# A change to a kernel

A Trainium2 kernel in raw Bass. Each change is traced through the code before it is run; then its result is given, and at the end why.

## The inputs

From the reference program:

~~~python
D_MODEL = 1024
BATCH = 1
SEQ = 256
DEPTH = 2
DEC_BATCH = 8
DEC_SEQ = 4
PAST_LEN = 1024
PAGE_SIZE = 128
C_CONV = 512
CONV_W = 31
N_HEADS = 8
N_KV = 2
HG = N_HEADS // N_KV
HEAD_DIM = 64
CMP_LEN = 32
CMP_STRIDE = 16
CMP_HID = 64
SLC_BLK = 64
N_SEL = 16
WINDOW = 512
ROPE_THETA = 10000.0
WIN_QBLK = 128
SLC_QBLK = 64
D_FF = ((-(-8 * D_MODEL // 3) + 255) // 256) * 256
ALPHA = (2.0 * DEPTH) ** 0.25
BETA = (8.0 * DEPTH) ** -0.25
LN_EPS = 1e-5
MASK_VALUE = -1e30
FORCE_SCORE = 1e4
KV_W = N_KV * HEAD_DIM
SPLIT_SIZES = (C_CONV, C_CONV, N_HEADS * HEAD_DIM, KV_W, KV_W, KV_W, KV_W, KV_W, KV_W, 3 * N_HEADS, D_MODEL, D_MODEL)
D_IN = sum(SPLIT_SIZES)
SCALE = HEAD_DIM ** -0.5
kernel_name = 'hybrid_conformer_nsa_decode_step'
~~~

The reference program's inputs, by name, type and shape:

~~~text
x_prompt: float32 [1, 256, 1024]
x_sample: float32 [8, 4, 1024]
cache_cmp_k: float32 [2, 80, 128, 2, 64]
cache_cmp_v: float32 [2, 80, 128, 2, 64]
cache_slc_k: float32 [2, 80, 128, 2, 64]
cache_slc_v: float32 [2, 80, 128, 2, 64]
state_win_k: float32 [2, 8, 512, 2, 64]
state_win_v: float32 [2, 8, 512, 2, 64]
state_conv: float32 [2, 8, 30, 512]
page_table: int32 [8, 8]
w_in: float32 [2, 1024, 4376]
cmp_pe_k: float32 [2, 32, 64]
cmp_w1_k: float32 [2, 32, 64, 64]
cmp_w2_k: float32 [2, 64, 64]
cmp_pe_v: float32 [2, 32, 64]
cmp_w1_v: float32 [2, 32, 64, 64]
cmp_w2_v: float32 [2, 64, 64]
conv_w: float32 [2, 31, 512]
conv_b: float32 [2, 512]
conv_ln_g: float32 [2, 512]
conv_ln_b: float32 [2, 512]
w_conv_out: float32 [2, 512, 1024]
w_attn_out: float32 [2, 512, 1024]
w_o: float32 [2, 1024, 1024]
ln1_g: float32 [2, 1024]
ln1_b: float32 [2, 1024]
w_gate: float32 [2, 1024, 2816]
w_up: float32 [2, 1024, 2816]
w_down: float32 [2, 2816, 1024]
ln2_g: float32 [2, 1024]
ln2_b: float32 [2, 1024]
~~~

## The kernel

This version passes the check below. Parts that the changes do not touch are left out, as marked.

~~~python
from contextlib import ExitStack
import numpy as np
import concourse.bass as bass
from concourse import mybir
F32 = mybir.dt.float32
F32R = mybir.dt.float32r
I32 = mybir.dt.int32
ALU = mybir.AluOpType
ACT = mybir.ActivationFunctionType
AX = mybir.AxisListType.X
P = 128
DEPTH, D_MODEL, SEQ, DEC_B, DEC_T = 2, 1024, 256, 8, 4
TOK = SEQ + DEC_B * DEC_T
NEW = DEC_B * DEC_T
PAST, PAGE, POOL = 1024, 128, 80
C_CONV, CONV_W = 512, 31
N_HEADS, N_KV, HD = 8, 2, 64
HG = N_HEADS // N_KV
CMP_LEN, STRIDE, SLC_BLK, WINDOW = 32, 16, 64, 512
D_FF = 2816
ALPHA = (2.0 * DEPTH) ** 0.25
EPS = 1e-5
SCALE = HD ** -0.5
MASKED = -1e30
GELU_C = 0.7978845608028654
KD = D_MODEL // P
KC = C_CONV // P
KF = D_FF // P
NCMP_P = (SEQ - CMP_LEN) // STRIDE + 1
NCMP_S = (PAST + DEC_T - CMP_LEN) // STRIDE + 1
PAGES = PAST // PAGE
HALF = SEQ // P
TAIL = CONV_W - 1
CH_IN = 8 + 6 + 4 + 16
CH_MIX = KD
CH_WO = KD
CH_GU = 2 * KF
CH_DOWN = KF
CHUNKS = CH_IN + CH_MIX + CH_WO + CH_GU + CH_DOWN
O_MIX = CH_IN
O_WO = O_MIX + 2 * KD
O_GU = O_WO + KD
O_DOWN = O_GU + 2 * KF
OUTS = O_DOWN + KD
SLOTS = 3
PAIRS = 3
AHEAD = SLOTS + PAIRS
SPLIT = CH_IN + CH_GU
EARLY = 18
LEAD = EARLY + PAIRS
PG_SLOTS = 3
SMALL = {}
_at = 0
for _n, _w in [("conv_w", KC * CONV_W), ("conv_b", KC), ("cg", KC), ("cb", KC), ("g1", KD), ("b1", KD), ("g2", KD),
               ("b2", KD), ("nsa", KD * 24), ("pek", 16), ("pev", 16)]:
    SMALL[_n] = slice(_at, _at + _w)
    _at += _w
N_SMALL = _at
CONST = {}
_at = 0
for _n, _w in [("ident", P), ("turn", P), ("mean_d", P), ("mean_c", P), ("group", P), ("cos", TOK), ("sin", TOK),
               ("causal", 2 * P), ("cmp_mask", HALF * 16), ("seen", HALF), ("new_mask", 2 * NEW), ("win_mask", 4),
               ("head", 8), ("spread", 2 * P), ("own_kv", 2), ("block", 14), ("masked", 14)]:
    CONST[_n] = slice(_at, _at + _w)
    _at += _w
N_CONST = _at
JOBS = [("g", 0)] + [("u", n) for n in range(4)] + [("g", 1)] + [("u", n) for n in range(4, 8)]
C_WIN, C_NW, C_CMP, C_NS, C_SLC, C_END = 0, 512, 544, 608, 640, 1664
def make_constants():
# ... lines 70 to 80 left out
    pos = np.concatenate([np.arange(SEQ), np.tile(PAST + np.arange(DEC_T), DEC_B)]).astype(np.float32)
# ... lines 82 to 105 left out
def decoder_kernel(nc, xT, consts, page_table, weights, small, w1, w2, cmp_pages, slc_pages, win, past_u,
                   yT, kv_out, p_conv_out, s_conv_out, win_out):
    with ExitStack() as ctx:
        def tile(name, *free):
            return ctx.enter_context(nc.sbuf_tensor(name, [P] + list(free), F32))
        class Signal:
            def __init__(self, name, per_layer, unit=1, ahead=True):
                self.ahead = ahead
                self.sem, self.per_layer, self.unit, self.name = ctx.enter_context(nc.semaphore(name)), per_layer, unit, name
                self.count = 0
            def __call__(self, layer, k):
                assert (-self.per_layer if self.ahead else 0) < k <= self.per_layer, (self.name, k)
                return self.sem, layer * (self.per_layer * self.unit) + (self.per_layer * self.ahead + k) * self.unit
            def up(self, instruction):
                self.count += 1
                instruction.then_inc(self.sem, self.unit)
                return self.count
            def begin(self, eng):
                eng.sem_inc(self.sem, self.per_layer * self.unit)
            def end(self):
                assert self.count == self.per_layer, (self.name, self.count, self.per_layer)
        x_hi = ctx.enter_context(nc.sbuf_tensor("x_hi", [P, KD, TOK], F32R))
        x_lo = ctx.enter_context(nc.sbuf_tensor("x_lo", [P, KD, TOK], F32R))
# ... lines 129 to 131 left out
        gate_a = hid[:, 0:KD * TOK].rearrange("p (k t) -> p k t", k=KD)
# ... lines 133 to 135 left out
        resv = res[:, :].rearrange("p (k t) -> p k t", k=KD)
# ... lines 137 to 144 left out
        nsa_hi = ctx.enter_context(nc.sbuf_tensor("nsa_hi", [P, KD, 24], F32R))
        nsa_lo = ctx.enter_context(nc.sbuf_tensor("nsa_lo", [P, KD, 24], F32R))
# ... lines 147 to 152 left out
        KCR, VCR, VSL, VWI, KSL, KWI = range(6)
# ... lines 154 to 181 left out
        w_hi = ctx.enter_context(nc.sbuf_tensor("w_hi", [P, PAIRS, 8, P], F32R))
        w_lo = ctx.enter_context(nc.sbuf_tensor("w_lo", [P, PAIRS, 8, P], F32R))
# ... lines 184 to 186 left out
        table = ctx.enter_context(nc.sbuf_tensor("table", [1, DEC_B * PAGES], I32))
        bank = [ctx.enter_context(nc.psum_tensor("proj%d" % i, [P, 512], F32)) for i in range(2)]
        ps_s = ctx.enter_context(nc.psum_tensor("ps_s", [P, 2, 512], F32))
        ps_w = ctx.enter_context(nc.psum_tensor("ps_w", [P, 512], F32))
        ps_t = ctx.enter_context(nc.psum_tensor("ps_t", [P, 2, 512], F32))
        ps_o = ctx.enter_context(nc.psum_tensor("ps_o", [P, 512], F32))
# ... lines 193 to 196 left out
        def k(name):
            return cst[:, CONST[name]]
        def s(name):
            return sm[:, SMALL[name]]
# ... lines 201 to 204 left out
        def slot_loads(slot, total_, slots):
            return len(range(slot, total_, slots))
# ... lines 207 to 213 left out
        win_stored = Signal("win_stored", 2, 16)
        out_done = Signal("out_done", OUTS)
        down_used = Signal("down_used", CH_DOWN - sum((8 * m + 8) % KF == 0 for m in range(CH_DOWN)))
        gates_done = Signal("gates_done", 1)
# ... lines 218 to 227 left out
        gs_done = Signal("gs_done", 2)
        gsum_done = Signal("gsum_done", 2)
        gt_done = Signal("gt_done", 2)
        gpv_done = Signal("gpv_done", 2)
        us_done = Signal("us_done", 8)
        ut_done = Signal("ut_done", 8)
        upv_done = Signal("upv_done", 8)
        out_read = [Signal("out_read%d" % i, OUTS // 2) for i in range(2)]
        ACT_ORDER, DVE_ORDER, POOL_ORDER = 256, 512, 64
        act_order = Signal("act_order", ACT_ORDER)
        gates_act = Signal("gates_act", 1)
        gates_read = Signal("gates_read", 1)
        xc_ready = Signal("xc_ready", 1)
        hi_ready = Signal("hi_ready", SPLIT)
        bias_half = Signal("bias_half", 1)
        x_hi_ready = Signal("x_hi_ready", 2 * KD)
        v_ready = Signal("v_ready", 2)
        h1_ready = Signal("h1_ready", 5)
        hsq_ready = Signal("hsq_ready", 5)
        hth_ready = Signal("hth_ready", 5)
        cmp_ready = Signal("cmp_ready", 5)
        squared = Signal("squared", 10)
        sd_ready = Signal("sd_ready", 3)
        swish_ready = Signal("swish_ready", 1)
        gexp1 = Signal("gexp1", 2)
        gwin_ready = Signal("gwin_ready", 2)
        gexp2 = Signal("gexp2", 2)
        gpt_act = Signal("gpt_act", 2)
        uexp = Signal("uexp", 8)
        upt_ready = Signal("upt_ready", 8)
        ax_ready = Signal("ax_ready", 2)
        x_ready = Signal("x_ready", 2 * KD)
        ffn_tanh = Signal("ffn_tanh", KF)
        dve_order = Signal("dve_order", DVE_ORDER)
        conv_ready = Signal("conv_ready", 1)
        roped = Signal("roped", 6)
        qs_ready = Signal("qs_ready", 1)
        hs_ready = Signal("hs_ready", 5)
        hin_ready = Signal("hin_ready", 5)
        hg_ready = Signal("hg_ready", 5)
        centered = Signal("centered", 10)
        normed = Signal("normed", 10)
        nsa_ready = Signal("nsa_ready", 1)
        bias_ready = Signal("bias_ready", 1)
        x_lo_ready = Signal("x_lo_ready", 2 * KD)
        x_sum = Signal("x_sum", 1)
        pool_order = Signal("pool_order", POOL_ORDER)
        lo_ready = Signal("lo_ready", SPLIT)
        conv_s_ready = Signal("conv_s_ready", 1)
        conv_act = Signal("conv_act", 1)
        spread_read = Signal("spread_read", 1)
        gneg1 = Signal("gneg1", 2)
        gimp = Signal("gimp", 2)
        gneg2 = Signal("gneg2", 2)
        gp_ready = Signal("gp_ready", 2)
        gpt_dve = Signal("gpt_dve", 2)
        gcopy_ready = Signal("gcopy_ready", 2)
        go_ready = Signal("go_ready", 2)
        us_read = Signal("us_read", 8)
        uneg = Signal("uneg", 8)
        up_ready = Signal("up_ready", 8)
        uo_ready = Signal("uo_ready", 8)
        mixed_ready = Signal("mixed_ready", KD)
        x_in = ctx.enter_context(nc.semaphore("x_in"))
        first_hi = ctx.enter_context(nc.semaphore("first_hi"))
        first_lo = ctx.enter_context(nc.semaphore("first_lo"))
        const_in = ctx.enter_context(nc.semaphore("const_in"))
        table_in = ctx.enter_context(nc.semaphore("table_in"))
        zeroed = ctx.enter_context(nc.semaphore("zeroed"))
        carrier_pe = ctx.enter_context(nc.semaphore("carrier_pe"))
        carrier_sp = ctx.enter_context(nc.semaphore("carrier_sp"))
        y_stored = ctx.enter_context(nc.semaphore("y_stored"))
        def last_out(j):
            if j < CH_IN:
                return j
            j -= CH_IN
            if j < CH_MIX:
                return O_MIX + 2 * j + 1
            j -= CH_MIX
            if j < CH_WO:
                return O_WO + j
            j -= CH_WO
            if j < CH_GU:
                return O_GU + j
            j -= CH_GU
            return O_DOWN + (8 * j + 7) // KF
        def before(i, total_, slots):
            if i >= slots:
                return i - slots, 0
            return max(range(i, total_, slots)), 1
        def split_of(j):
            if j < CH_IN:
                return j
            j -= CH_IN + CH_MIX + CH_WO
            return CH_IN + j if 0 <= j < CH_GU else None
        def last_use(j):
            n = j - (CHUNKS - CH_DOWN)
            if n < 0 or (8 * n + 8) % KF == 0:
                return out_done, last_out(j) + 1
            return down_used, n + 1 - sum((8 * m + 8) % KF == 0 for m in range(n))
        SPLIT_CHUNKS = [j for j in range(CHUNKS) if split_of(j) is not None]
        def page_user(i):
            return (h_done, i + 1) if i < 4 else (gpv_done, (i - 4) // 2 + 1)
        def layers(eng):
            return eng.Fori(0, DEPTH)
        block = ctx.enter_context(nc.Block())
        @block.sync
        def _(sp):
            for sig in chunk_in + [small_in]:
                sig.begin(sp)
            sp.dma_start(resv, xT).then_inc(x_in, 16)
            sp.dma_start(table[:], page_table).then_inc(table_in, 16)
            sp.wait_ge(table_in, 16)
            def wait_alone(sem, value):
                sp.wait_ge(sem, value)
                sp.sem_inc(carrier_sp, 1)
            def load_chunk(layer, j):
                slot = j % SLOTS
                user, back = before(j, CHUNKS, SLOTS)
                if split_of(user) is None:
                    signal, n = last_use(user)
                    sp.wait_ge(*signal(layer, n - back * signal.per_layer))
                else:
                    sp.wait_ge(*lo_ready(layer, split_of(user) + 1 - back * SPLIT))
                chunk_in[slot].up(sp.dma_start(wch[:, slot], weights[bass.ds(layer, 1), j].rearrange(
                    "a p (k n) -> p (a k) n", k=8)))
            def load_pages(layer, i, first=0, n=2 * PAGES):
                slot = i % PG_SLOTS
                if first == 0:
                    user, back = before(i, 8, PG_SLOTS)
                    sig, count = page_user(user)
                    wait_alone(*sig(layer, count - back * sig.per_layer))
                source = cmp_pages if i < 4 else slc_pages
                def load_page(j):
                    page = sp.value_load(table[0:1, bass.ds((i % 4) * 2 * PAGES + j, 1)], min_val=0, max_val=POOL - 1)
                    sp.dma_start(pg[:, slot, bass.ds(j, 1)], source[bass.ds(layer, 1), bass.ds(page, 1)].rearrange(
                        "a b p n -> p (a b) n")).then_inc(pages_in[slot].sem, 16)
                if n < 4:
# ... lines 366 to 371 left out
            def load_window(layer, gr):
                wait_alone(*gpv_done(layer, gr))
                wait_alone(*win_stored(layer, gr))
                win_in.up(sp.dma_start(wn[:], win[bass.ds(layer, 1), 4 * gr:4 * gr + 4].rearrange("a b p n -> p (a b) n")))
            def load_past(layer):
                wait_alone(*conv_s_ready(layer, 0))
                wait_alone(*conv_stored(layer, 0))
                past_in.up(sp.dma_start(u_s[:], past_u[bass.ds(layer, 1)].rearrange("a p c b t -> p (a c) b t")))
# ... lines 380 to 396 left out
            def body(layer, more):
                for j in range(LEAD, CHUNKS):
# ... lines 399 to 405 left out
                    if 0 <= n < 4:
                        load_pages(layer, 7, 4 * n, 4)
                    n = j - (CHUNKS - CH_DOWN - CH_GU) - 1
                    if more and 0 <= n < 6 * PAGES:
                        load_pages(layer + 1, n // (2 * PAGES), n % (2 * PAGES), 1)
# ... lines 411 to 418 left out
            sp.wait_ge(*x_ready(DEPTH - 1, 2 * KD))
            sp.dma_start(yT, resv).then_inc(y_stored, 16)
            sp.wait_ge(y_stored, 16)
            sp.wait_ge(*kv_stored(DEPTH - 1, 1))
# ... lines 423 to 425 left out
        def _(pool):
# ... lines 427 to 437 left out
            def low_part(layer, n):
                j = SPLIT_CHUNKS[n]
                pool.wait_ge(*hi_ready(layer, n + 1))
                raw = wch[:, j % SLOTS].rearrange("p k n -> p (k n)")
                hi = w_hi[:, n % PAIRS].rearrange("p k n -> p (k n)")
                lo = w_lo[:, n % PAIRS].rearrange("p k n -> p (k n)")
                lo_ready.up(nc.gpsimd.tensor_tensor(lo, raw, hi.bitcast(F32), ALU.subtract))
            with layers(pool) as layer:
                for n in range(18 + PAIRS):
                    low_part(layer, n)
                pool.wait_ge(*out_read[1](layer, KC))
                pool.wait_ge(*small_in(layer, 3))
                out = conv[:, :, SEQ:TOK].rearrange("p c (b t) -> p c b t", b=DEC_B)
                def tap_weight(w):
                    return w.unsqueeze(2).unsqueeze(3).broadcast_to([P, KC, DEC_B, DEC_T])
                def do(i):
                    pool.wait_ge(*pool_order(layer, pool_order.up(i)))
# ... lines 455 to 459 left out
                conv_s_ready.up(nc.gpsimd.tensor_tensor(out, out, tap_weight(s("conv_b")), ALU.add))
                for n in range(18 + PAIRS, SPLIT):
                    low_part(layer, n)
                pool.sem_inc(pool_order.sem, POOL_ORDER - pool_order.count)
# ... lines 464 to 467 left out
        def _(pe):
            mm = nc.tensor.matmul
            for sig in (out_done, down_used, gates_turned, gout_turned, gates_done, turned, v_turned, bias_done, h_done, w2_done, stat_done, spread_done, gm_done, gs_done,
                        gsum_done, gt_done, gpv_done, us_done, ut_done, upv_done):
                sig.begin(pe)
            pe.wait_ge(first_lo, KD)
            state = {"out": 0}
            def weight(layer, j):
                slot = j % SLOTS
                pe.wait_ge(*chunk_in[slot](layer, j // SLOTS + 1))
                return wch[:, slot]
            def start_out(layer, o):
                assert o == state["out"]
                state["out"] += 1
                pe.wait_ge(*out_read[o % 2](layer, o // 2))
                return bank[o % 2][:, 0:TOK]
            def project(layer, o, j, moving):
                ps = start_out(layer, o)
                w = weight(layer, j)
                for kb in range(8):
                    last = mm(ps, w[:, kb], moving(kb), start=kb == 0, stop=kb == 7)
                out_done.up(last)
            def project_x(layer, o, j, first):
                ps = start_out(layer, o)
                n = split_of(j)
                pe.wait_ge(*lo_ready(layer, n + 1))
                hi, lo = w_hi[:, n % PAIRS], w_lo[:, n % PAIRS]
                for kb in range(KD):
                    if first is not None:
                        pe.wait_ge(*x_lo_ready(layer, first + kb + 1))
                    mm(ps, hi[:, kb], x_hi[:, kb], start=kb == 0, stop=False)
                    mm(ps, lo[:, kb], x_hi[:, kb], start=False, stop=False)
                    last = mm(ps, hi[:, kb], x_lo[:, kb], start=False, stop=kb == KD - 1)
                out_done.up(last)
            def branch_out(layer, n):
                src = conv if n < KD else attn
                ps = start_out(layer, O_MIX + n)
                w = weight(layer, CH_IN + n // 2)
                for kb in range(4):
                    last = mm(ps, w[:, 4 * (n % 2) + kb], src[:, kb], start=kb == 0, stop=kb == 3)
                out_done.up(last)
            def fill(layer):
                o = state["out"]
                if o < CH_IN:
                    project_x(layer, o, o, None)
                else:
                    if o == O_MIX:
                        pe.wait_ge(*conv_act(layer, 1))
                    branch_out(layer, o - O_MIX)
            def statistics(layer, n, source, mean, ready):
                ps = stat_ps[stat_done.count]
                for kb in range(n):
                    ready(kb)
                    last = mm(ps, mean, source[:, kb], start=kb == 0, stop=kb == n - 1)
                stat_done.up(last)
            def compress(layer, i):
# ... lines 524 to 529 left out
                else:
# ... lines 531 to 535 left out
                    else:
                        pe.wait_ge(*hs_ready(layer, i - 1))
                    ps = (ps_t[:, 0], ps_w)[i % 2]
                    for c in range(2):
                        for sp_ in range(8):
                            moving = pg[:, slot, :, c * P + sp_ * 16:c * P + sp_ * 16 + 16]
                            last = mm(ps[:, 256 * c:256 * c + 256], w1_sb[:, c, sp_], moving, start=sp_ == 0, stop=sp_ == 7)
                h_done.up(last)
            def second(layer, i):
# ... lines 545 to 577 left out
            def unit_probs(u):
                base = (u % 2) * 1056
                return res[:, base:base + 1024].rearrange("p (a n) -> p a n", a=4), res[:, base + 1024:base + 1056]
# ... lines 581 to 593 left out
            def unit_values(layer, u):
                t = u % HALF
                pe.wait_ge(*upt_ready(layer, u + 1))
                mm(ps_o[:, 0:P], vp_cmp[0:32], sq[0:32, 1024:1024 + P], start=True, stop=False, skip_group_check=True)
                for g in range(2):
                    for br in range(2):
                        for kt in range(t + 1):
                            at = ((2 * g + br) * 2 + kt) * P
                            last = mm(ps_o[64 * g:64 * g + 64, 0:P], v_tok[:, br, kt, 64 * g:64 * g + 64], sq[:, at:at + P],
                                      start=False, stop=br == 1 and kt == t, skip_group_check=True)
                upv_done.up(last)
            def pages_of(gr, b):
                return (4 + 2 * gr + b // 2) % PG_SLOTS, (b % 2) * PAGES
# ... lines 607 to 631 left out
            def group_sum(layer, gr):
                pe.wait_ge(*gimp(layer, gr + 1))
                if gr == 0:
                    pe.wait_ge(*spread_read(layer, 1))
                gsum_done.up(mm(ps_g[:, 0:14], k("group"), imp[:, 1, 0:14], start=True, stop=True))
            def group_transpose(layer, gr):
                pe.wait_ge(*gp_ready(layer, gr + 1))
                for i in range(8):
                    pe.transpose(ps_s[:, i // 4, (i % 4) * P:(i % 4) * P + P], res[:, C_SLC + i * P:C_SLC + i * P + P], k("ident"))
                for j in range(4):
                    pe.transpose(ps_w[:, j * P:j * P + P], res[:, C_WIN + j:C_WIN + WINDOW:4], k("ident"))
                gt_done.up(pe.transpose(ps_m[:, 0:P], res[:, C_NW:C_NW + P], k("ident")))
# ... lines 644 to 659 left out
            def group_turn(layer, gr):
                pe.wait_ge(*gcopy_ready(layer, gr + 1))
                gout_turned.up(pe.transpose(ps_o[:, P:2 * P], group_rows, k("ident")))
            with layers(pe) as layer:
# ... lines 664 to 717 left out
                pe.wait_ge(*roped(layer, 6))
                statistics(layer, KC, conv, k("mean_c"), lambda kb: None)
                second(layer, 4)
                fill(layer)
                statistics(layer, KC, sqv, k("mean_c"), lambda kb: pe.wait_ge(*squared(layer, kb // 2 + 1)))
                pe.wait_ge(*centered(layer, 2))
                for gr in range(2):
# ... lines 725 to 733 left out
                    fill(layer)
                    if kind == "u" and n % 4 == 0:
                        group_turn(layer, n // 4)
                    steps[kind][1](layer, n)
                    if at + 1 < len(JOBS):
                        next_kind, m = JOBS[at + 1]
                        steps[next_kind][0](layer, m)
                    fill(layer)
                    steps[kind][2](layer, n)
                pe.wait_ge(*uo_ready(layer, 8))
                for n in range(KD):
                    branch_out(layer, KD + n)
                for which in range(2):
                    if which == 0:
                        for n in range(KD):
                            def mixed(kb, n=n):
                                if n == 0:
                                    pe.wait_ge(*mixed_ready(layer, kb + 1))
                                return gate_a[:, kb]
                            project(layer, O_WO + n, CH_IN + CH_MIX + n, mixed)
                        first = O_WO
                    else:
                        for n in range(2 * KF):
                            project_x(layer, O_GU + n, CH_IN + CH_MIX + CH_WO + n, 0 if n == 0 else None)
                        for n in range(KD):
                            ps = start_out(layer, O_DOWN + n)
                            if n == 0:
                                pe.wait_ge(*out_read[1](layer, O_DOWN // 2))
                            for kb in range(KF):
                                blk = n * KF + kb
                                w = weight(layer, CHUNKS - CH_DOWN + blk // 8) if blk % 8 == 0 or kb == 0 else w
                                last = mm(ps, w[:, blk % 8], hidv[:, kb], start=kb == 0, stop=kb == KF - 1)
                                if blk % 8 == 7 and kb < KF - 1:
                                    down_used.up(last)
                            out_done.up(last)
                        first = O_DOWN
                    def summed(kb):
                        pe.wait_ge(*out_read[(first + kb) % 2](layer, (first + kb) // 2 + 1))
                    statistics(layer, KD, resv, k("mean_d"), summed)
                    statistics(layer, KD, sqv, k("mean_d"), lambda kb: pe.wait_ge(*squared(layer, 3 + 4 * which + kb // 2)))
            for sig in (out_done, down_used, gates_turned, gout_turned, gates_done, turned, v_turned, bias_done, h_done, w2_done, stat_done, spread_done, gm_done, gs_done,
                        gsum_done, gt_done, gpv_done, us_done, ut_done, upv_done):
                sig.end()
        @block.scalar
        def _(act):
            owned = (act_order, gates_act, hi_ready, bias_half, x_hi_ready, gates_read, xc_ready, v_ready, h1_ready, hsq_ready, hth_ready, cmp_ready, squared, sd_ready,
                     swish_ready, gexp1, gwin_ready, gexp2, gpt_act, uexp, upt_ready, ax_ready, x_ready, ffn_tanh)
            for sig in owned + (out_read[0], out_read[1], kv_stored, conv_stored, win_stored):
# ... lines 782 to 784 left out
            for c in range(KD):
                nc.scalar.activation(x_hi[:, c], resv[:, c], ACT.Copy).then_inc(first_hi, 1)
            def high_part(layer, n):
                if n >= SPLIT:
                    return
                user, back = before(n, SPLIT, PAIRS)
                j = SPLIT_CHUNKS[n]
                act.wait_ge(*chunk_in[j % SLOTS](layer, j // SLOTS + 1))
                act.wait_ge(*out_done(layer, last_out(SPLIT_CHUNKS[user]) + 1 - back * OUTS))
                hi_ready.up(nc.scalar.activation(w_hi[:, n % PAIRS].rearrange("p k n -> p (k n)"),
                                                 wch[:, j % SLOTS].rearrange("p k n -> p (k n)"), ACT.Copy))
            def do(out, in_, func, sig=None, wait=True, **kw):
                i = nc.scalar.activation(out, in_, func, **kw)
                sig = sig or act_order
                n = sig.up(i)
                if wait:
                    act.wait_ge(*sig(now["layer"], n))
            def read_out(o, out, func, wait=False, **kw):
                act.wait_ge(*out_done(now["layer"], o + 1))
                i = nc.scalar.activation(out, bank[o % 2][:, 0:TOK], func, **kw)
                i.then_inc(out_read[o % 2].sem, 1)
            def h1_copy(layer, i):
                act.wait_ge(*h_done(layer, i + 1))
                act.wait_ge(*hs_ready(layer, i - 1))
                if i == 4:
                    do(h1[0:64, 0].rearrange("e a b c n -> e (a b c n)")[:, 0:64], ps_w[64:128, 0:64], ACT.Copy, h1_ready)
                    return
                ps = (ps_t[:, 0], ps_w)[i % 2]
                for g in range(2):
                    src = ps[64:128, :].rearrange("e (c m n) -> e c m n", c=2, n=16)[:, :, :, 8 * g:8 * g + 8]
                    dst = h1[0:64, i % 2, :, g, :, 0:64].rearrange("e c b (j n) -> e c b j n", n=8)
                    src = src.rearrange("e c (b j) n -> e c b j n", b=2)
                    for c in range(2):
                        do(dst[:, c], src[:, c], ACT.Copy, h1_ready if g and c else None, wait=g and c)
            def gelu_act(layer, i):
                n = 64 if i == 4 else 512
                hsf = hs[0:64].rearrange("e a b c n -> e (a b c n)")[:, 0:n]
                gf = gel[0:64].rearrange("e a b c n -> e (a b c n)")[:, 0:n]
                act.wait_ge(*hs_ready(layer, i + 1))
                do(gf, hsf, ACT.Square, hsq_ready)
                act.wait_ge(*hin_ready(layer, i + 1))
                do(gf, gf, ACT.Tanh, hth_ready, scale=GELU_C)
            def second_out(layer, i):
                act.wait_ge(*w2_done(layer, i + 1))
                if i == 4:
                    act.wait_ge(*us_done(layer, 0))
                    act.wait_ge(*upv_done(layer, 0))
                    for g in range(2):
                        do(kp_cmp[64 * g:64 * g + 64, 16 * g:16 * g + 16], ps_o[64 * g:64 * g + 64, 0:16], ACT.Copy, scale=0.5, wait=False)
                    do(vp_cmp[0:32].rearrange("p (g d) -> p g d", g=2)[:, 0], ps_o[0:32, 64:128], ACT.Copy,
                       scale=k("own_kv")[0:32, 0:1])
# ... lines 836 to 839 left out
                b = 2 * i
                do(k_cmp[:, b:b + 2], ps_o[:, 0:P].rearrange("p (b n) -> p b n", b=2), ACT.Copy, scale=0.5, wait=False)
                v = ps_o[0:64, P:3 * P].rearrange("p (b n) -> p b n", b=2)
                do(v_misc[32:64, b:b + 2], v[0:32], ACT.Copy, scale=0.5, wait=False)
                do(v_misc[64:95, b:b + 2], v[32:63], ACT.Copy, cmp_ready, scale=0.5)
            def norm_sd_squares(layer, which, source, n):
                for part in range(n // 2):
                    cols = slice(2 * part * TOK, 2 * (part + 1) * TOK)
                    act.wait_ge(*centered(layer, (4 * which - 2 if which else 0) + part + 1))
                    do(sq[:, cols], source[:, cols], ACT.Square, squared, wait=False)
            def norm_sd_root(layer, which):
                act.wait_ge(*stat_done(layer, 2 * which + 2))
                do(rstd, stat_ps[2 * which + 1], ACT.Sqrt, sd_ready, bias=eps[:, 0:1])
            def unit_act(layer, u, part):
# ... lines 854 to 863 left out
                else:
# ... lines 865 to 870 left out
                    dst = sq[:, 0:1024].rearrange("p (a n) -> p a n", a=4)[:, :, 0:n]
                    do(dst, src, ACT.Copy, wait=False)
                    do(sq[0:32, 1024:1024 + P], ps_o[0:32, P:2 * P], ACT.Copy, upt_ready)
            def group_act(layer, gr, part):
# ... lines 875 to 889 left out
            with layers(act) as layer:
                now["layer"] = layer
                fills = iter(range(18, CH_IN))
                def fill_out():
                    o = next(fills, None)
                    if o is None:
                        return
                    dst = gate_a[:, o - 18] if o < 26 else gate_b[:, o - 26]
                    read_out(o, dst, ACT.Tanh, scale=0.5)
                    if o + PAIRS < CH_IN:
                        high_part(layer, o + PAIRS)
                def chunk_read(o):
                    high_part(layer, o + PAIRS)
# ... lines 903 to 913 left out
                for o, dst in zip(range(8, 18), [kv[:, KCR], kv[:, VCR], k_raw[:, 0], kv[:, VSL], k_raw[:, 1], kv[:, VWI]]
                                  + [q_raw[:, c] for c in range(4)]):
                    read_out(o, dst, ACT.Copy)
                    chunk_read(o)
                    if o == 9:
                        act.wait_ge(*gates_turned(layer, 1))
                        do(gates[:], ps_s[:, 0, 0:72].rearrange("p (t n) -> p t n", t=3), ACT.Copy, gates_read)
                act.wait_ge(*bias_done(layer, 1))
                do(h1[0:64, 1].rearrange("e a b c n -> e (a b c n)")[:, 0:4], ps_g[64:128, 0:4], ACT.Copy, bias_half)
                h1_copy(layer, 0)
                gelu_act(layer, 0)
# ... lines 925 to 930 left out
                for c in range(2):
                    for g in range(2):
                        for par in range(2):
                            src = kv[64 * g:64 * g + 64, KCR + c, 0:SEQ].rearrange("p (n s q) -> p q s n", q=2, s=8)[:, par]
                            last = c and g and par
                            do(xc[64 * par:64 * par + 64, c, :, 16 * g:16 * g + 16], src, ACT.Copy, xc_ready if last else None, wait=False)
                h1_copy(layer, 2)
                second_out(layer, 1)
                act.wait_ge(*v_turned(layer, 1))
                do(v_tok[:].rearrange("p a b n -> p (a b n)"), ps_s[:, 0], ACT.Copy, v_ready, wait=False)
                act.wait_ge(*v_turned(layer, 2))
                act.wait_ge(*gpv_done(layer, 0))
                for rows, at in (((0, 32), 0), ((96, 128), P)):
                    src = ps_s[0:32, 1, at:at + P].unsqueeze(1).broadcast_to([32, DEC_B, P])
                    do(v_misc[rows[0]:rows[1]], src, ACT.Copy, v_ready if at else None)
                act.wait_ge(*roped(layer, 2))
                act.dma_start(kv_out[bass.ds(layer, 1)].rearrange("a p c t -> p (a c) t"), kv[:]).then_inc(kv_stored.sem, 16)
# ... lines 948 to 967 left out
                def window_out(gr):
                    act.wait_ge(*win_in(layer, gr + 1))
                    act.dma_start(win_out[bass.ds(layer, 1), 4 * gr:4 * gr + 4].rearrange("a b p n -> p (a b) n"), wn[:]).then_inc(win_stored.sem, 16)
                window_out(0)
                group_act(layer, 0, 0)
                for at, (kind, n) in enumerate(JOBS):
                    if kind == "g":
                        fill_out()
                    fill_out()
                    (group_act if kind == "g" else unit_act)(layer, n, 1)
                    if at + 1 < len(JOBS):
                        next_kind, m = JOBS[at + 1]
                        if next_kind == "g":
                            window_out(m)
                        (group_act if next_kind == "g" else unit_act)(layer, m, 0)
                    fill_out()
                for which in range(2):
                    if which == 0:
                        act.wait_ge(*x_sum(layer, 1))
                        do(res[:], res[:], ACT.Copy, ax_ready, scale=ALPHA)
                        for n in range(CH_IN, CH_IN + PAIRS):
                            high_part(layer, n)
                    else:
                        for i in range(KF):
                            act.wait_ge(*out_done(layer, O_GU + 2 * i + 1))
                            if i >= 2:
                                act.wait_ge(*out_read[0](layer, O_GU // 2 + i - 1))
                            do(act_t[:, i % 2], bank[0][:, 0:TOK], ACT.Tanh, ffn_tanh, wait=False, scale=0.5)
                            high_part(layer, CH_IN + 2 * i + PAIRS)
                            high_part(layer, CH_IN + 2 * i + PAIRS + 1)
                            if i == 2:
                                act.wait_ge(*x_lo_ready(layer, KD))
                                do(res[:], res[:], ACT.Copy, ax_ready, scale=ALPHA)
                    norm_sd_squares(layer, 1 + which, res[:], KD)
                    norm_sd_root(layer, 1 + which)
                    gn, bn = (s("g1"), s("b1")) if which == 0 else (s("g2"), s("b2"))
                    for c in range(KD):
                        if c % 2 == 0:
                            act.wait_ge(*normed(layer, 3 + 4 * which + c // 2))
                        do(resv[:, c], resv[:, c], ACT.Identity, x_ready, scale=gn[:, c:c + 1], bias=bn[:, c:c + 1], wait=False)
                        if c:
                            act.wait_ge(*x_ready(layer, KD * which + c))
                            do(x_hi[:, c - 1], resv[:, c - 1], ACT.Copy, x_hi_ready, wait=False)
                    act.wait_ge(*x_ready(layer, KD * which + KD))
                    do(x_hi[:, KD - 1], resv[:, KD - 1], ACT.Copy, x_hi_ready, wait=True)
                act.sem_inc(act_order.sem, ACT_ORDER - act_order.count)
                act_order.count = ACT_ORDER
# ... lines 1015 to 1017 left out
        def _(dve):
            v = nc.vector
            owned = (dve_order, nsa_ready, bias_ready, x_lo_ready, x_sum, conv_ready, roped, qs_ready, hs_ready, hin_ready, hg_ready, centered, normed, conv_act,
                     spread_read, gneg1, gimp, gneg2, gp_ready, gpt_dve, gcopy_ready, go_ready, us_read, uneg, up_ready, uo_ready, mixed_ready)
            for sig in owned:
                sig.begin(dve)
            for c in range(KD):
                dve.wait_ge(first_hi, c + 1)
                v.tensor_tensor(x_lo[:, c], resv[:, c], x_hi[:, c].bitcast(F32), ALU.subtract).then_inc(first_lo, 1)
            dve.wait_ge(zeroed, 1)
            now = {}
            def do(i, sig=None, wait=True):
                sig = sig or dve_order
                n = sig.up(i)
                if wait:
                    dve.wait_ge(*sig(now["layer"], n))
            def read_out(o, i, wait=True):
                i.then_inc(out_read[o % 2].sem, 1)
                if wait:
                    dve.wait_ge(*out_read[o % 2](now["layer"], o // 2 + 1))
# ... lines 1038 to 1051 left out
            def compress_dve(layer, i, fill=0):
# ... lines 1053 to 1065 left out
                else:
                    ps = (ps_t[:, 0], ps_w)[i % 2]
                    for c in range(2):
                        for g in range(2):
                            src = ps[0:64, 256 * c:256 * c + 256].rearrange("e (m n) -> e m n", n=16)[:, :, 8 * g:8 * g + 8]
                            do(v.scalar_tensor_tensor(
                                out=hs[0:64, c, g].rearrange("e b (j n) -> e (b j) n", n=8), in0=src, scalar=h_bias[0:64, c:c + 1],
# ... lines 1073 to 1090 left out
                else:
                    do(v.scalar_tensor_tensor(out=hgf, in0=gf, scalar=1.0, in1=hsf, op0=ALU.add, op1=ALU.mult), hg_ready)
            def center(layer, which, source, n):
                dve.wait_ge(*stat_done(layer, 2 * which + 1))
                ps = stat_ps[2 * which]
                for part in range(n // 2):
                    two = source[:, 2 * part:2 * part + 2]
                    do(v.tensor_tensor(two, two, ps.unsqueeze(1).broadcast_to([P, 2, TOK]), ALU.subtract), centered, wait=False)
                dve.wait_ge(*centered(layer, centered.count))
            def normalise(layer, which, source, n):
                dve.wait_ge(*sd_ready(layer, which + 1))
                do(v.reciprocal(rstd, rstd))
                for part in range(n // 2):
                    two = source[:, 2 * part:2 * part + 2]
                    do(v.tensor_tensor(two, two, rstd.unsqueeze(1).broadcast_to([P, 2, TOK]), ALU.mult), normed, wait=False)
# ... lines 1106 to 1140 left out
            def unit_out(layer, u):
                c, t = divmod(u, HALF)
                dve.wait_ge(*upv_done(layer, u + 1))
                do(v.tensor_copy(attn[:, c, t * P:t * P + P], ps_o[:, 0:P]), uo_ready)
# ... lines 1145 to 1158 left out
                def every4(first):
                    return res[:, C_CMP + first:C_CMP + first + 53:4]
# ... lines 1161 to 1180 left out
            def group_second(layer, gr):
                dve.wait_ge(*gexp2(layer, gr + 1))
                do(v.reciprocal(total[:, 1:3], total[:, 1:3]))
                do(v.tensor_tensor(share[:, 1:3], total[:, 1:3], gates_s[:, gr, 1:3], ALU.mult))
                do(v.tensor_scalar(res[:, C_NS:C_END], res[:, C_NS:C_END], share[:, 1:2], None, ALU.mult))
                do(v.tensor_scalar(res[:, C_WIN:C_CMP], res[:, C_WIN:C_CMP], share[:, 2:3], None, ALU.mult), gp_ready)
            def group_third(layer, gr):
                dve.wait_ge(*gt_done(layer, gr + 1))
                dve.wait_ge(*upv_done(layer, 4 * gr))
                do(v.tensor_copy(sq[:, 1024:1536], ps_w[:, :]), wait=False)
                do(v.tensor_copy(sq[:, 1536:1664], ps_m[:, 0:P]), gpt_dve)
            def group_copy(layer, gr):
                dve.wait_ge(*gpv_done(layer, gr + 1))
                do(v.tensor_copy(group_rows, ps_o[:, 0:P]), gcopy_ready)
            def group_out(layer, gr):
                if gr == 0:
                    dve.wait_ge(*conv_stored(layer, 2))
                dve.wait_ge(*gout_turned(layer, gr + 1))
                for g in range(2):
                    rows = slice(64 * g, 64 * g + 64)
                    src = ps_o[rows, P:2 * P].rearrange("p (b g h t) -> p g b h t", b=4, g=2, h=HG)[:, g]
                    first = SEQ + 16 * gr
                    dst = attn[rows, :, first:first + 16].rearrange("p h (b t) -> p b h t", b=4)
                    do(v.tensor_copy(dst, src), go_ready if g else None)
            with layers(dve) as layer:
# ... lines 1206 to 1209 left out
                def take_u(c):
                    dve.wait_ge(*out_read[0](layer, c + 1))
                    su = sig_u[:, c % 2]
                    do(v.tensor_scalar(su, su, 0.5, 0.5, ALU.mult, ALU.add))
                    o = 2 * c + 1
                    dve.wait_ge(*out_done(layer, o + 1))
                    do(v.tensor_tensor(u_p[:, c, TAIL:TAIL + SEQ], bank[1][:, 0:SEQ], su[:, 0:SEQ], ALU.mult), wait=False)
                    read_out(o, v.tensor_tensor(u_s[:, c, :, TAIL:], bank[1][:, SEQ:TOK].rearrange("p (b t) -> p b t", b=DEC_B),
                                                su[:, SEQ:TOK].rearrange("p (b t) -> p b t", b=DEC_B), ALU.mult))
# ... lines 1219 to 1271 left out
                def merge(n):
                    gate = (gate_a[:, n] if n < KD else gate_b[:, n - KD])
                    o = O_MIX + n
                    dve.wait_ge(*out_done(layer, o + 1))
                    read_out(o, v.scalar_tensor_tensor(out=gate, in0=gate, scalar=1.0, in1=bank[o % 2][:, 0:TOK],
                                                       op0=ALU.add, op1=ALU.mult))
                def fill_out():
                    o = next(outs)
                    if o >= O_MIX:
                        merge(o - O_MIX)
# ... lines 1282 to 1286 left out
                    if kind == "u" and n % 4 == 0:
                        group_out(layer, n // 4)
                    if kind == "g":
                        fill_out()
                    fill_out()
                    if kind == "g":
                        group_third(layer, n)
                    if at + 1 < len(JOBS):
                        next_kind, m = JOBS[at + 1]
                        (group_first if next_kind == "g" else unit_first)(layer, m)
                    fill_out()
                    (group_copy if kind == "g" else unit_out)(layer, n)
                dve.wait_ge(*ut_done(layer, 8))
                do(v.tensor_tensor(res[:], x_hi[:].rearrange("p k t -> p (k t)").bitcast(F32),
                                   x_lo[:].rearrange("p k t -> p (k t)").bitcast(F32), ALU.add), x_sum)
                for n in range(KD):
                    merge(KD + n)
                    do(v.tensor_tensor(gate_a[:, n], gate_a[:, n], gate_b[:, n], ALU.add), mixed_ready, wait=False)
                for which in range(2):
                    if which == 1:
                        for i in range(KF):
                            o = O_GU + 2 * i
                            dve.wait_ge(*ffn_tanh(layer, i + 1))
                            read_out(o, v.scalar_tensor_tensor(out=act_g[:, i % 2], in0=act_t[:, i % 2], scalar=1.0, in1=bank[0][:, 0:TOK],
                                                               op0=ALU.add, op1=ALU.mult))
                            dve.wait_ge(*out_done(layer, o + 2))
                            read_out(o + 1, v.tensor_tensor(hidv[:, i], act_g[:, i % 2], bank[1][:, 0:TOK], ALU.mult), wait=False)
                    first = O_WO if which == 0 else O_DOWN
                    dve.wait_ge(*ax_ready(layer, which + 1))
                    for n in range(KD):
                        o = first + n
                        dve.wait_ge(*out_done(layer, o + 1))
                        read_out(o, v.scalar_tensor_tensor(out=resv[:, n], in0=bank[o % 2][:, 0:TOK], scalar=0.5, in1=resv[:, n],
                                                           op0=ALU.mult, op1=ALU.add), wait=False)
                    center(layer, 1 + which, resv, KD)
                    normalise(layer, 1 + which, resv, KD)
                    for c in range(KD):
                        dve.wait_ge(*x_hi_ready(layer, KD * which + c + 1))
                        do(v.tensor_tensor(x_lo[:, c], resv[:, c], x_hi[:, c].bitcast(F32), ALU.subtract), x_lo_ready, wait=False)
                    dve.wait_ge(*x_lo_ready(layer, KD * which + KD))
                dve.sem_inc(dve_order.sem, DVE_ORDER - dve_order.count)
                dve_order.count = DVE_ORDER
            for sig in owned:
                sig.end()
def _arrange(a):
    g = {n: np.asarray(v) for n, v in a.items()}
    x = np.concatenate([g["x_prompt"].reshape(SEQ, D_MODEL), g["x_sample"].reshape(NEW, D_MODEL)])
    xT = x.T.reshape(KD, P, TOK).transpose(1, 0, 2)
    def blocks(w):
        return w.reshape(w.shape[0] // P, P, w.shape[1] // P, P).transpose(0, 2, 1, 3)
    weights, small, w1, w2 = [], [], [], []
    for l in range(DEPTH):
        w_in = g["w_in"][l]
        cuts = np.cumsum([C_CONV, C_CONV, 512, P, P, P, P, P, P, 24, D_MODEL])
        ua, ug, q, kc, vc, ks, vs, kw, vw, nsa, ga, gb = np.split(w_in, cuts, axis=1)
# ... lines 1342 to 1346 left out
        for w in (g["w_conv_out"][l], wao):
            chunks.append(blocks(w).transpose(1, 0, 2, 3).reshape(CH_MIX // 2, 8, P, P))
        chunks.append(blocks(g["w_o"][l]).transpose(1, 0, 2, 3))
        gu = np.stack([g["w_gate"][l].reshape(D_MODEL, KF, P), g["w_up"][l].reshape(D_MODEL, KF, P)], 2).reshape(D_MODEL, 2 * D_FF)
# ... lines 1351 to 1353 left out
        def cols(v):
            return v.reshape(-1, P).T
        def halves(w):
            return w.reshape(2, 8, 2, HD, -1).transpose(2, 3, 1, 0, 4).reshape(P, -1)
# ... lines 1358 to 1364 left out
    def cmp_layout(c):
        return c.reshape(DEPTH, POOL, 8, 8, 2, 2, HD).transpose(0, 1, 4, 6, 3, 5, 2).reshape(DEPTH, POOL, P, P)
# ... lines 1367 to 1377 left out
_OUTS = {"yT": (P, KD, TOK), "kv_out": (DEPTH, P, 6, TOK), "p_conv_out": (DEPTH, P, KC, TAIL),
# ... lines 1379 to 1393 left out
def kernel(**inputs):
    import concourse.bacc as bacc
    from concourse.bass_utils import run_bass_kernel_spmd
    arrays = _arrange(inputs)
    nc = bacc.Bacc("TRN2", target_bir_lowering=False, num_devices=1)
    args = {n: nc.dram_tensor(n + "_in", a.shape, mybir.dt.from_np(a.dtype), kind="ExternalInput").ap() for n, a in arrays.items()}
    outs = {n: nc.dram_tensor(n, shape, F32, kind="ExternalOutput").ap() for n, shape in _OUTS.items()}
    decoder_kernel(nc, **args, **outs)
    r = run_bass_kernel_spmd(nc, [{n + "_in": a for n, a in arrays.items()}], core_ids=[0])
    return _restore({n: np.asarray(r.results[0][n]) for n in _OUTS})
~~~

## The check

Each version is built for the chip and then run in the instruction-level simulator with its race detector on. The run must end, and the outputs must be finite and agree with the reference within bounds. A version can fail by a data race, a semaphore race, a deadlock, NaN or inf, wrong values, a read of memory that it has not written, or a refusal by the build. The simulator fills memory that was never written with NaN and refuses most reads of bytes that still belong to an earlier tile.

## Change 1, to the kernel above

~~~diff
--- before.py
+++ after.py
@@ -45,7 +45,7 @@
 SLOTS = 3
 PAIRS = 3
 AHEAD = SLOTS + PAIRS
-SPLIT = CH_IN + CH_GU
+SPLIT = CH_IN + CH_WO + CH_GU
 EARLY = 18
 LEAD = EARLY + PAIRS
 PG_SLOTS = 3
@@ -240,7 +240,7 @@
         xc_ready = Signal("xc_ready", 1)
         hi_ready = Signal("hi_ready", SPLIT)
         bias_half = Signal("bias_half", 1)
-        x_hi_ready = Signal("x_hi_ready", 2 * KD)
+        x_hi_ready = Signal("x_hi_ready", 3 * KD)
         v_ready = Signal("v_ready", 2)
         h1_ready = Signal("h1_ready", 5)
         hsq_ready = Signal("hsq_ready", 5)
@@ -269,7 +269,7 @@
         normed = Signal("normed", 10)
         nsa_ready = Signal("nsa_ready", 1)
         bias_ready = Signal("bias_ready", 1)
-        x_lo_ready = Signal("x_lo_ready", 2 * KD)
+        x_lo_ready = Signal("x_lo_ready", 3 * KD)
         x_sum = Signal("x_sum", 1)
         pool_order = Signal("pool_order", POOL_ORDER)
         lo_ready = Signal("lo_ready", SPLIT)
@@ -318,8 +318,8 @@
         def split_of(j):
             if j < CH_IN:
                 return j
-            j -= CH_IN + CH_MIX + CH_WO
-            return CH_IN + j if 0 <= j < CH_GU else None
+            j -= CH_IN + CH_MIX
+            return CH_IN + j if 0 <= j < CH_WO + CH_GU else None
         def last_use(j):
             n = j - (CHUNKS - CH_DOWN)
             if n < 0 or (8 * n + 8) % KF == 0:
@@ -481,12 +481,6 @@
                 state["out"] += 1
                 pe.wait_ge(*out_read[o % 2](layer, o // 2))
                 return bank[o % 2][:, 0:TOK]
-            def project(layer, o, j, moving):
-                ps = start_out(layer, o)
-                w = weight(layer, j)
-                for kb in range(8):
-                    last = mm(ps, w[:, kb], moving(kb), start=kb == 0, stop=kb == 7)
-                out_done.up(last)
             def project_x(layer, o, j, first):
                 ps = start_out(layer, o)
                 n = split_of(j)
@@ -746,15 +740,11 @@
                 for which in range(2):
                     if which == 0:
                         for n in range(KD):
-                            def mixed(kb, n=n):
-                                if n == 0:
-                                    pe.wait_ge(*mixed_ready(layer, kb + 1))
-                                return gate_a[:, kb]
-                            project(layer, O_WO + n, CH_IN + CH_MIX + n, mixed)
+                            project_x(layer, O_WO + n, CH_IN + CH_MIX + n, 0 if n == 0 else None)
                         first = O_WO
                     else:
                         for n in range(2 * KF):
-                            project_x(layer, O_GU + n, CH_IN + CH_MIX + CH_WO + n, 0 if n == 0 else None)
+                            project_x(layer, O_GU + n, CH_IN + CH_MIX + CH_WO + n, KD if n == 0 else None)
                         for n in range(KD):
                             ps = start_out(layer, O_DOWN + n)
                             if n == 0:
@@ -985,7 +975,12 @@
                     if which == 0:
                         act.wait_ge(*x_sum(layer, 1))
                         do(res[:], res[:], ACT.Copy, ax_ready, scale=ALPHA)
-                        for n in range(CH_IN, CH_IN + PAIRS):
+                        for c in range(KD):
+                            act.wait_ge(*mixed_ready(layer, c + 1))
+                            do(x_hi[:, c], gate_a[:, c], ACT.Copy, x_hi_ready, wait=False)
+                            if c in (5, 7):
+                                high_part(layer, CH_IN + (c - 5) // 2)
+                        for n in range(CH_IN + 2, CH_IN + CH_WO + PAIRS):
                             high_part(layer, n)
                     else:
                         for i in range(KF):
@@ -993,10 +988,10 @@
                             if i >= 2:
                                 act.wait_ge(*out_read[0](layer, O_GU // 2 + i - 1))
                             do(act_t[:, i % 2], bank[0][:, 0:TOK], ACT.Tanh, ffn_tanh, wait=False, scale=0.5)
-                            high_part(layer, CH_IN + 2 * i + PAIRS)
-                            high_part(layer, CH_IN + 2 * i + PAIRS + 1)
+                            high_part(layer, CH_IN + CH_WO + 2 * i + PAIRS)
+                            high_part(layer, CH_IN + CH_WO + 2 * i + PAIRS + 1)
                             if i == 2:
-                                act.wait_ge(*x_lo_ready(layer, KD))
+                                act.wait_ge(*x_lo_ready(layer, 2 * KD))
                                 do(res[:], res[:], ACT.Copy, ax_ready, scale=ALPHA)
                     norm_sd_squares(layer, 1 + which, res[:], KD)
                     norm_sd_root(layer, 1 + which)
@@ -1299,9 +1294,15 @@
                 dve.wait_ge(*ut_done(layer, 8))
                 do(v.tensor_tensor(res[:], x_hi[:].rearrange("p k t -> p (k t)").bitcast(F32),
                                    x_lo[:].rearrange("p k t -> p (k t)").bitcast(F32), ALU.add), x_sum)
+                def low_features(c, n, source):
+                    dve.wait_ge(*x_hi_ready(layer, n + 1))
+                    do(v.tensor_tensor(x_lo[:, c], source[:, c], x_hi[:, c].bitcast(F32), ALU.subtract), x_lo_ready, wait=False)
                 for n in range(KD):
                     merge(KD + n)
                     do(v.tensor_tensor(gate_a[:, n], gate_a[:, n], gate_b[:, n], ALU.add), mixed_ready, wait=False)
+                    if n:
+                        low_features(n - 1, n - 1, gate_a)
+                low_features(KD - 1, KD - 1, gate_a)
                 for which in range(2):
                     if which == 1:
                         for i in range(KF):
@@ -1321,9 +1322,8 @@
                     center(layer, 1 + which, resv, KD)
                     normalise(layer, 1 + which, resv, KD)
                     for c in range(KD):
-                        dve.wait_ge(*x_hi_ready(layer, KD * which + c + 1))
-                        do(v.tensor_tensor(x_lo[:, c], resv[:, c], x_hi[:, c].bitcast(F32), ALU.subtract), x_lo_ready, wait=False)
-                    dve.wait_ge(*x_lo_ready(layer, KD * which + KD))
+                        low_features(c, KD * (which + 1) + c, resv)
+                    dve.wait_ge(*x_lo_ready(layer, KD * (which + 2)))
                 dve.sem_inc(dve_order.sem, DVE_ORDER - dve_order.count)
                 dve_order.count = DVE_ORDER
             for sig in owned:
~~~

### Trace

1. The diff, in order.
 - `SPLIT` becomes 34 + 8 + 44 = 86 (was 78). It sizes `hi_ready`, `lo_ready`, `high_part` and the Pool loop.
 - `x_hi_ready` and `x_lo_ready` go from 16 to 24 per layer.
 - `split_of` now covers chunks 42..93 (WO and GU) as n = 34..85.
 - PE: `project` is removed; WO goes through `project_x` with first=0, and GU's first becomes KD.
 - ACT: writes `x_hi[:, c]` from `gate_a[:, c]`, with high parts at c = 5 and 7, then n = 36..44. The FFN high parts shift by 8, and the `res` scaling waits for `x_lo_ready` 16.
 - DVE: `low_features` writes `x_lo` from `gate_a`, and later from `resv` with shifted counts.
 - No tensor, bank or space changes.

2. Is each split index produced exactly once? The fills end at o + PAIRS < 34, so n = 33 is the last of them. `if c in (5, 7)` gives `CH_IN + (c - 5) // 2` = 34 and 35. `range(CH_IN + 2, CH_IN + CH_WO + PAIRS)` gives 36..44. The FFN gives 42 + 2i + 3 and + 4: i=0 gives 45 and 46, i=10 gives 65 and 66, i=20 gives 85 and 86, of which 86 returns at `if n >= SPLIT`. i=21 returns twice. The printed part is gapless and reaches 86; Pool's `range(18 + PAIRS, SPLIT)` matches.

3. 86 is not a multiple of 3; does the pair slot break at the layer edge? Slots restart at n % 3 per layer. `max(range(i, total_, slots))` gives 84, 85 and 83 for i = 0, 1, 2, whose slots are 0, 1 and 2. The wait becomes `last_out(...) + 1 - OUTS` of the new layer, which is the old layer's last use. `before` closes this.

4. Which instructions still read `x_hi` when ACT overwrites it with features? The readers are PE's input projections and DVE's sum. ACT has `act.wait_ge(*x_sum(layer, 1))`, and the sum's increment fires on completion. For PE, c=0 waits for `mixed_ready` 1, which follows `merge(KD)`, which waits `out_done` for O_MIX + 8 = 42, so count 43. All 34 input outputs precede that, and the Trainium skill's tensor engine page states that matmuls start and complete in program order. c=3 and c=7 wait on still later outputs. Ordered.

5. And `x_lo`? DVE's sum is a `do` with its default wait, so its read is complete. `low_features(0, ...)` is issued after `merge(KD + 1)`, which implies PE has finished the input projections. It also waits for `x_hi_ready` 1. Safe.

6. Is `gate_a[:, c]` complete before both reads? The add is `mixed_ready, wait=False`. ACT waits `mixed_ready(layer, c + 1)`. DVE reads it only after `x_hi_ready(layer, n + 1)`, which ACT raises after that same wait, so DVE's read of its own result goes through a semaphore chain. The Vector engine page warns that a same-engine read after write needs a semaphore; this chain supplies one.

7. Does the ACT/DVE handshake deadlock? DVE at n=1 has raised `mixed_ready` 2, then waits for `x_hi_ready` 1, which needs only `mixed_ready` 1. At n=6 it waits for `x_hi_ready` 6 (c=5), which ACT issues before `high_part(34)`. At n=7 it has merged O_MIX + 15 and raised `mixed_ready` 8 before waiting for c=6, which may stand behind `high_part(34)`.
 That high part needs chunk 42 in slot 0. Its user is chunk 39, `last_out` = 34 + 10 + 1 = 45, so `out_done` 46. At c=5 the merge of O_MIX + 13 = 47 is already done, so the load is free to go. `high_part(35)` needs chunk 43, user 40, output 47, finished. n=36 needs chunk 44, user 41, output 49, which `mixed_ready` 8 already implies. Some of the sync loop's lines in `body` are left out and are not judged.

8. High parts 37..44 sit before ACT's squares; can ACT block WO? n=37 waits for its user 34, output O_WO = 50, count 51. PE needs `lo_ready` 35 and `x_lo_ready` 1..8, neither needing more of ACT than is already issued. Output 52 needs the bank read by DVE, whose `ax_ready(layer, 1)` was raised before the feature loop. n=40 waits for output 53; n=44 waits for user 41, output 57, the last WO output. None needs `squared`, so there is no cycle.
 Chunk 52 for n=44 has user 49, so `lo_ready(layer, 42)`. Pool reaches it after `hi_ready` 42, n=41. Also free.

9. Removing `project` removed PE's `chunk_in` wait for WO and the `mixed_ready` wait. The raw chunk is now read by ACT, which waits `chunk_in[j % SLOTS](layer, j // SLOTS + 1)`, and by Pool, behind `hi_ready`. PE reads only `w_hi` and `w_lo` after `lo_ready(layer, n + 1)`. Slot reuse now goes through `sp.wait_ge(*lo_ready(...))`, which follows both readers. Rewriting `w_hi` waits for `out_done`, and `w_lo` is rewritten only after `hi_ready`, which carries it. The removed waits are replaced.

10. Counts of the x signals. Features take 1..8, LN1 9..16, LN2 17..24. `low_features(c, KD * (which + 1) + c, resv)` waits 9..16, then 17..24. The waits `KD * (which + 2)` are 16 and 24. GU's first output with first=KD waits 9..16; the `res` scaling at i=2 waits for 16, when DVE's reads of `resv` are over. Totals match 24 at `end()`. `project_x` adds first + kb + 1, and the bound in `Signal.__call__` admits k from -23. Layer-start calls are left out; an index counted back from the layer's end keeps naming the last eight.

11. Does LN1's rewrite of `x_hi` race with WO reads? ACT waits on `normed`, which follows `sd_ready`, `stat_done` 4, and PE's statistics issued after every WO matmul. `x_lo` follows `x_hi_ready`. Closed by that chain.

12. `gate_a` lies in `hid`, which the FFN rewrites if `hidv` shares it. ACT's reads complete before `x_hi_ready`, DVE's before `x_lo_ready` 8, which PE waits for before output 50. FFN writes follow GU outputs, so they come later.

13. Values: three products, hi·hi, lo·hi and hi·lo, replace one fp32 product for `w_o`, the scheme already used for GU. The moving operand is the same `gate_a` columns, and `w[:, kb]` has the same layout in the split tiles. ACT copies SBUF fp32 into F32R and DVE subtracts in SBUF; both operand kinds already occur in this kernel. The dropped lo·lo term is small.

14. Weighing: no fault found. The riskiest new access is ACT's feature write to `x_hi[:, c]` after the input projections; `act.wait_ge(*mixed_ready(layer, c + 1))` together with the `x_sum` wait closes it. What remains uncertain is the left-out layer start and sync body. The forecast is a pass.

Verdict before the run: it passes the check (chance of passing: 90 in 100).

### Result

The version passed the check.

## Why change 1 passed

A near version deadlocked:

~~~text
DeadlockException: Deadlock detected!
simulate(): machine quiescent with 7 timeline(s) still parked — deadlock:
  Core 0: ACT waits for SP, SP waits for PE, PE waits for ACT.
  The program has branches, so an instruction said to be still to come may never run.
  Core 0: ACT is stuck at I-8590 (EventSemaphore, just before kernel.py:784): chunk_in1 (Sem101) is 848 and must be >= 864. SP I-705 (DMACopy, kernel.py:352) adds 16 on each pass of its loop, and SP is stuck in that loop at I-1498; 70 more instructions would add to it.
[cut]
~~~

From that version to this one:

~~~diff
--- before.py
+++ after.py
@@ -976,10 +976,10 @@
                         act.wait_ge(*x_sum(layer, 1))
                         do(res[:], res[:], ACT.Copy, ax_ready, scale=ALPHA)
-                        for n in range(CH_IN, CH_IN + PAIRS):
-                            high_part(layer, n)
                         for c in range(KD):
                             act.wait_ge(*mixed_ready(layer, c + 1))
                             do(x_hi[:, c], gate_a[:, c], ACT.Copy, x_hi_ready, wait=False)
-                        for n in range(CH_IN + PAIRS, CH_IN + CH_WO + PAIRS):
+                            if c in (5, 7):
+                                high_part(layer, CH_IN + (c - 5) // 2)
+                        for n in range(CH_IN + 2, CH_IN + CH_WO + PAIRS):
                             high_part(layer, n)
                     else:
~~~

The weak place is ACT's in-order stream set against DVE's new `low_features` waits. `high_part(35)` needs chunk 43 in slot 1. That load waits for chunk 40's last output, O_MIX + 13 = 47, so `out_done` 48. Output 47 needs the merge of output 45, and DVE reaches that only if ACT supplies `x_hi_ready` on the way.

The near version issued `high_part` 34 to 36 before the feature loop. DVE then merges outputs 42 and 43 and waits for `x_hi_ready` 1. PE finishes output 45, so chunk 42 can load, but output 46 needs 44 read. Chunk 43 never comes. The message agrees: 39 loads a layer in slot 1 give 624 + 15·16 = 864 needed, and 848 is 14 loads, the last being chunk 40. The message's cycle line has PE waiting for ACT and does not name DVE; DVE's place between them follows from the printed waits: output 46 needs the merge of 44, which DVE issues only after `x_hi_ready` 1.

Here `if c in (5, 7):` puts 34 after `mixed_ready` 6 (output 47 merged) and 35 after `mixed_ready` 8 (output 49). Chunks 42 and 43, and chunk 44 for n=36 after the loop, are then each asked for when their slot's user has finished; the later ones are step 8's. Before the change the calls for n = 34 to 36 sat just as early, then for chunks 50 to 52, but DVE's merge loop waited on nothing that ACT issues after them.

The rule comes from the code's waits, with ACT's strict FIFO from the Trainium skill's PSUM page: a blocked wait holds all later work on that engine.

The trace in hindsight. The forecast was right. Step 7 decided it: it set chunk 42 against `out_done` 46 and chunk 43 against output 47, and found both already merged at the point where ACT asks. The near run confirms that this was the edge. Step 7 left the hidden lines of `body` unjudged, step 10 the left-out layer start, and step 12 the unseen view `hidv`; the pass settles these for the simulator and its checks only. A run on the chip is not run.

To carry over. When a change adds a two-way handshake between engines that also feed a slot ring, check for each blocking call that the outputs freeing its slot need nothing issued later on the same engine.
